# A change to a kernel

A Trainium2 kernel in Tile. Each change is traced through the code before it is run; then its result is given, and at the end why.

## The inputs

From the reference program:

~~~python
D_MODEL = 1024
BATCH = 1
SEQ = 512
DEPTH = 2
N_HEADS = 16
HEAD_DIM = D_MODEL // N_HEADS
HD = N_HEADS * HEAD_DIM
D_FF = ((8 * D_MODEL + 3 * 256 - 1) // (3 * 256)) * 256
PLE_DIM = 256
BLOCK_Q = 128
N_A = DEPTH // 2
N_B = DEPTH - N_A
EPS = 1e-6
kernel_name = 'yoco_stickbreak_fox_hybrid'
_drawn_inputs = setup_inputs
def setup_inputs(seed: int = 0) -> dict:
    key = jax.random.key(seed)
    ks = jax.random.split(key, 20)
    f32 = jnp.float32
    def w(k, shape, fan_in, extra=1.0):
        return jax.random.normal(k, shape, f32) * (fan_in ** -0.5) * extra
    def gain(k, shape):
        return 1.0 + 0.05 * jax.random.normal(k, shape, f32)
    res_scale = (2.0 * DEPTH) ** -0.5
    return {
        'x': jax.random.normal(ks[0], (BATCH, SEQ, D_MODEL), f32),
        'p': jax.random.normal(ks[1], (DEPTH, BATCH, SEQ, PLE_DIM), f32),
        'attn_norm_g': gain(ks[2], (DEPTH, D_MODEL)),
        'sb_w_qkv': w(ks[3], (N_A, D_MODEL, 3 * HD), D_MODEL),
        'sb_w_o': w(ks[4], (N_A, HD, D_MODEL), HD, res_scale),
        'shared_norm_g': gain(ks[5], (D_MODEL,)),
        'shared_w_kvf': w(ks[6], (D_MODEL, 2 * HD + N_HEADS), D_MODEL),
        'shared_b_f': 0.1 * jax.random.normal(ks[7], (N_HEADS,), f32),
        'shared_k_norm_g': gain(ks[8], (HEAD_DIM,)),
        'fox_w_q': w(ks[9], (N_B, D_MODEL, HD), D_MODEL),
        'fox_q_norm_g': gain(ks[10], (N_B, HEAD_DIM)),
        'fox_w_o': w(ks[11], (N_B, HD, D_MODEL), HD, res_scale),
        'ffn_norm_g': gain(ks[12], (DEPTH, D_MODEL)),
        'ffn_w_gu': w(ks[13], (DEPTH, D_MODEL, 2 * D_FF), D_MODEL),
        'ffn_w_d': w(ks[14], (DEPTH, D_FF, D_MODEL), D_FF, res_scale),
        'ple_norm_g': gain(ks[15], (DEPTH, D_MODEL)),
        'ple_w_gate': w(ks[16], (DEPTH, D_MODEL, D_MODEL), D_MODEL),
        'ple_w_proj': w(ks[17], (DEPTH, PLE_DIM, D_MODEL), PLE_DIM, res_scale),
    }
def setup_inputs(seed=0):
    import zlib
    import numpy as np
    out = dict(_drawn_inputs(seed))
    spreads = {}
    factors = {'attn_norm_g': 2.671,
     'shared_norm_g': 3.205,
     'shared_b_f': 5.806,
     'shared_k_norm_g': 8.0,
     'fox_q_norm_g': 6.839,
     'ple_norm_g': 8.0}
    for name, (base, spread) in spreads.items():
        noise = np.random.default_rng([zlib.crc32(name.encode()), seed]).standard_normal(out[name].shape)
        drawn = base * np.exp(spread * noise) if base else spread * noise
        out[name] = __import__('jax').numpy.asarray(drawn.astype(out[name].dtype))
    for name, factor in factors.items():
        out[name] = (out[name] * factor).astype(out[name].dtype)
    return out
~~~

## The kernel

This version passes the check below.

~~~python
from contextlib import ExitStack, nullcontext
import numpy as np
import concourse.bass as bass
import concourse.tile as tile
from concourse import mybir
from concourse.masks import make_identity
from concourse._compat import with_exitstack
F32 = mybir.dt.float32
F32R = mybir.dt.float32r
AF = mybir.ActivationFunctionType
ALU = mybir.AluOpType
PSUM = bass.MemoryType.PSUM
P = 128
S = 512
ND = 8
NF = 22
NH = 16
NP = 8
EPS = 1e-6
EXPLN = "natural_log_exp_and_others"
LASTS = [(0, 384), (384, 128)]
FULL = [(0, 512)]
G_ATTN = (0, 32)
G_FFN = (8, 40)
G_PLE = (16, 48)
G_SHARED = 24
C_KG, C_QG, C_BF = 56, 57, 58
NG = 60
WO_SPLIT = 4
I32 = mybir.dt.int32
BF16 = mybir.dt.bfloat16
def run(steps):
    while True:
        try:
            next(steps)
        except StopIteration as e:
            return e.value
class Filler:
    def __init__(self):
        self.queue = []
    def add(self, name, steps):
        self.queue.append((name, steps))
    def pump(self, n):
        while n > 0 and self.queue:
            try:
                next(self.queue[0][1])
                n -= 1
            except StopIteration:
                self.queue.pop(0)
                n -= 1
    def finish(self, name):
        while any(q[0] == name for q in self.queue):
            self.pump(1)
    def drain(self):
        while self.queue:
            self.pump(1)
@with_exitstack
def trunk(ctx, tc, xT, pT, small, wf, wall, out, dump=None):
    nc = tc.nc
    dump = dump or {}
    const = ctx.enter_context(tc.tile_pool(name="const", bufs=1))
    res = ctx.enter_context(tc.tile_pool(name="res", bufs=1))
    wpool = ctx.enter_context(tc.tile_pool(name="wpool", bufs=3))
    tp = ctx.enter_context(tc.tile_pool(name="tp", bufs=4))
    ppool = {}
    dpool = ctx.enter_context(tc.tile_pool(name="dpool", bufs=1, space=bass.MemoryType.DRAM))
    sm = const.tile([P, NG], F32, name="sm")
    nc.sync.dma_start(sm, small)
    h = []
    for k in range(ND):
        h.append(res.tile([P, S], F32, name=f"h{k}", tag=f"h{k}"))
    ident = const.tile([P, P], F32, name="ident")
    make_identity(nc, ident)
    identb = const.tile([P, P], BF16, name="identb")
    nc.vector.tensor_copy(identb, ident)
    masks = []
    for i, (op, fill) in enumerate(((ALU.is_gt, -1.0e30), (ALU.is_ge, 1.0e30))):
        mf = tp.tile([P, S], F32, name="mf", tag="ta")
        nc.gpsimd.memset(mf[:, :P], 0.0)
        nc.gpsimd.affine_select(out=mf[:, :P], in_=mf[:, :P], pattern=[[1, P]], compare_op=op,
                                fill=fill, base=0, channel_multiplier=-1)
        mb = const.tile([P, P], BF16, name=f"mask{i}")
        nc.vector.tensor_copy(mb, mf[:, :P])
        masks.append(mb)
    one = const.tile([P, 1], F32, name="one")
    nc.vector.memset(one, 1.0)
    gq8 = const.tile([P, 1], F32, name="gq8")
    nc.vector.tensor_scalar_mul(gq8, sm[:, C_QG:C_QG + 1], -0.125)
    def table(name):
        tc.keep_in_program_order(nc.scalar.preload_act_table_set(name))
    def minus(out, a, b):
        nc.vector.tensor_tensor(out, a, b.bitcast(F32), ALU.subtract)
    raws, units = {}, {}
    gains = {}
    state = {"unit": 0, "block": 0, "low": "vector"}
    NU = wall.shape[0]
    def fetch(u):
        raws[u] = wpool.tile([P, 1024], F32, name=f"raw{u}", tag="raw", bufs=2)
        nc.sync.dma_start(raws[u], wall[u])
    def load_unit(u):
        if u not in raws:
            fetch(u)
        raw = raws.pop(u)
        wh = wpool.tile([P, 1024], F32R, name=f"wh{u}", tag="wh", bufs=WBUFS)
        wl = wpool.tile([P, 1024], F32R, name=f"wl{u}", tag="wl", bufs=WBUFS)
        if u in gains:
            c0, nk = gains[u]
            n = 1024 // nk
            for k in range(nk):
                c, g = slice(k * n, (k + 1) * n), sm[:, c0 + k:c0 + k + 1]
                nc.scalar.activation(wh[:, c], raw[:, c], AF.Copy, scale=g)
                nc.vector.scalar_tensor_tensor(wl[:, c], raw[:, c], g, wh[:, c].bitcast(F32),
                                               ALU.mult, ALU.subtract)
        else:
            nc.scalar.copy(wh, raw)
            if state["low"] == "dma":
                nc.scalar.activation(wl, raw, AF.Copy, scale=-1.0)
                nc.gpsimd.dma_start(wl, wall[u], accum_op=ALU.add)
            else:
                minus(wl, raw, wh)
        units[u] = (wh, wl)
    def block(b, nb=1):
        u = b // 8
        while state["unit"] <= min(u + AHEAD, NU - 1):
            load_unit(state["unit"])
            state["unit"] += 1
        wh, wl = units[u]
        c = (b % 8) * P
        return wh[:, c:c + nb * P], wl[:, c:c + nb * P]
    def take(n):
        b = state["block"]
        state["block"] = b + n
        return b
    bh = [res.tile([P, ND, S], F32R, name=f"bh{i}", tag=f"bh{i}") for i in range(2)]
    bl = [res.tile([P, ND, S], F32R, name=f"bl{i}", tag=f"bl{i}") for i in range(2)]
    acc = res.tile([P, S], F32, name="acc")
    def emit_x(k, buf, gcol, square=True, c0=0, cn=S):
        c = slice(c0, c0 + cn)
        xh, xl, x = bh[buf][:, k, c], bl[buf][:, k, c], h[k][:, c]
        if gcol is None:
            nc.scalar.copy(xh, x)
            minus(xl, x, xh)
        else:
            g = sm[:, gcol + k:gcol + k + 1]
            nc.scalar.activation(xh, x, AF.Copy, scale=g)
            nc.vector.scalar_tensor_tensor(xl, x, g, xh.bitcast(F32), ALU.mult, ALU.subtract)
        if square:
            add_square(k, c0, cn)
    def add_square(k, c0=0, cn=S):
        c = slice(c0, c0 + cn)
        if k == 0:
            nc.scalar.activation(acc[:, c], h[k][:, c], AF.Square)
        else:
            sq = tp.tile([P, S], F32, name="sq", tag="ta")
            nc.scalar.activation(sq[:, :cn], h[k][:, c], AF.Square)
            nc.vector.tensor_tensor(acc[:, c], acc[:, c], sq[:, :cn], ALU.add)
    def newton(m, n, i):
        r = tp.tile([P, n], F32, name="r", tag=f"r{i}")
        u = tp.tile([P, n], F32, name="u", tag=f"u{i}")
        nc.vector.tensor_single_scalar(u.bitcast(I32), m.bitcast(I32), 1, op=ALU.arith_shift_right)
        nc.vector.tensor_scalar(r.bitcast(I32), u.bitcast(I32), -1.0, float(0x5F3759DF),
                                op0=ALU.mult, op1=ALU.add)
        for _ in range(3):
            nc.vector.tensor_tensor(u, r, r, ALU.mult)
            nc.vector.scalar_tensor_tensor(u, u, -0.5, m, ALU.mult, ALU.mult)
            nc.vector.scalar_tensor_tensor(r, u, 1.5, r, ALU.add, ALU.mult)
        return r
    def pin(mm, first):
        if first:
            tc.keep_in_program_order(mm)
    def norm_sums(pool=None, tag="d"):
        ps = (pool or ppool["d"]).tile([P, S], F32, name="ssq", tag=tag)
        for j in range(4):
            pin(nc.tensor.matmul(ps[:, j:j + 1], acc[:, j * P:(j + 1) * P], one, start=True, stop=True),
                j == 0)
        m = tp.tile([P, 4], F32, name="m", tag="m")
        nc.vector.tensor_scalar(m, ps[:, :4], 1.0 / 1024, EPS, op0=ALU.mult, op1=ALU.add)
        return m, newton(m, 4, 4)
    def norm_spread(r, pool, tag):
        pb = pool.tile([P, S], F32, name="pb", tag=tag)
        for j in range(4):
            pin(nc.tensor.matmul(pb[:, j * P:(j + 1) * P], r[:, j:j + 1].to_broadcast([P, P]), ident,
                                 start=True, stop=True), j == 0)
        rb = tp.tile([P, S], F32, name="rb", tag="rb", bufs=1)
        nc.scalar.copy(rb, pb)
        return rb
    def norm_bounce(r):
        row = dpool.tile([4, P], F32, name="row", tag="row", bufs=2)
        nc.sync.dma_start(row.rearrange("j p -> p j"), r)
        rb = tp.tile([P, S], F32, name="rb", tag="rb", bufs=1)
        nc.sync.dma_start(rb, row.rearrange("j p -> (j p)").unsqueeze(0).to_broadcast([P, S]))
        return rb
    def mm3(ps, wblk, xh, xl, first, last):
        wh, wl = wblk
        nc.tensor.matmul(ps, wh, xh, start=first, stop=False)
        nc.tensor.matmul(ps, wh, xl, start=False, stop=False)
        nc.tensor.matmul(ps, wl, xh, start=False, stop=last)
    def dense_steps(b0, xs, c0=0, cn=S):
        ps = ppool["d"].tile([P, S], F32, name="ps", tag="d")
        for i, (xh, xl) in enumerate(xs):
            mm3(ps[:, :cn], block(b0 + i), xh[:, c0:c0 + cn], xl[:, c0:c0 + cn],
                i == 0, i == len(xs) - 1)
            if i < len(xs) - 1:
                yield
        return ps
    def dense(*args):
        return run(dense_steps(*args))
    def operand(buf, ks=range(ND)):
        return [(bh[buf][:, k, :], bl[buf][:, k, :]) for k in ks]
    def grow(n, ps, c0=0, cn=S):
        nc.vector.tensor_tensor(h[n][:, c0:c0 + cn], h[n][:, c0:c0 + cn], ps[:, :cn], ALU.add)
    def ffn(layer, buf, g_next):
        last = layer == 1
        with tc.tile_pool(name=f"pf{layer}", bufs=8, space=PSUM, reuse_waits="tile") as ppool["d"], \
                tc.tile_pool(name=f"ffn{layer}", bufs=1, reuse_waits="tile") as fp, \
                tc.tile_pool(name=f"fft{layer}", bufs=2, reuse_waits="tile") as ft:
            NO = NF - ND
            eh = fp.tile([P, NO, S], F32R, name="eh")
            el = fp.tile([P, NO, S], F32R, name="el")
            acts = operand(1 - buf) + [(eh[:, f, :], el[:, f, :]) for f in range(NO)]
            xs = operand(buf)
            table("silu_and_others")
            rb = None
            waiting = []
            def gated():
                f, g, u = waiting.pop(0)
                s = ft.tile([P, S], F32, name="s", tag="s")
                nc.vector.tensor_tensor(s, g, rb, ALU.mult)
                nc.scalar.activation(s, s, AF.Silu)
                nc.vector.tensor_tensor(s, s, u, ALU.mult)
                nc.vector.tensor_tensor(s, s, rb, ALU.mult)
                ah, al = acts[f]
                nc.scalar.copy(ah, s)
                minus(al, s, ah)
            for f in range(NF):
                g = dense(take(8), xs)
                u = dense(take(8), xs)
                waiting.append((f, g, u))
                if f == 0:
                    m, r = norm_sums()
                elif f == 1:
                    rb = norm_bounce(r)
                    gated()
                    gated()
                else:
                    gated()
            table("sigmoid_and_others")
            pf = ft.tile([P, 2, S], F32, name="pf", tag="pf", bufs=1)
            ph = ft.tile([P, 2, S], F32R, name="ph", tag="ph", bufs=1)
            pl = ft.tile([P, 2, S], F32R, name="pl", tag="pl", bufs=1)
            nc.sync.dma_start(pf, pT[layer].rearrange("p (k s) -> p k s", k=2))
            nc.scalar.copy(ph, pf)
            minus(pl, pf, ph)
            for n in range(ND):
                grow(n, dense(take(NF), acts))
                emit_x(n, buf, G_PLE[layer])
            dumph(f"h_ffn{layer}")
            px = [(ph[:, k, :], pl[:, k, :]) for k in range(2)]
            tiles = [(n, 0, S) for n in range(ND)]
            tiles[-1:] = [(ND - 1, c0, cn) for c0, cn in LASTS]
            def gate():
                n, c0, cn, pp, pg = waiting.pop(0)
                s = ft.tile([P, S], F32, name="s", tag="s")
                nc.vector.tensor_tensor(s[:, :cn], pg[:, :cn], rb[:, c0:c0 + cn], ALU.mult)
                nc.scalar.activation(s[:, :cn], s[:, :cn], AF.Sigmoid)
                nc.vector.tensor_tensor(s[:, :cn], s[:, :cn], pp[:, :cn], ALU.mult)
                grow(n, s, c0, cn)
                if last:
                    nc.sync.dma_start(out[:, n * S + c0:n * S + c0 + cn], h[n][:, c0:c0 + cn])
                else:
                    emit_x(n, 1 - buf, g_next, True, c0, cn)
            blocks = [take(10) for n in range(ND)]
            for i, (n, c0, cn) in enumerate(tiles):
                if i == 0:
                    pp = dense(blocks[n], px, c0, cn)
                pg = dense(blocks[n] + 2, xs, c0, cn)
                if i > 0:
                    pp = dense(blocks[n], px, c0, cn)
                waiting.append((n, c0, cn, pp, pg))
                if i == 0:
                    m, r = norm_sums()
                elif i == 1:
                    rb = norm_bounce(r)
                    gate()
                    gate()
                else:
                    gate()
            dumph(f"h_ple{layer}")
    def dumph(name):
        if name in dump:
            for k in range(ND):
                nc.sync.dma_start(dump[name][:, k * S:(k + 1) * S], h[k])
    def attention(layer, buf):
        stick = layer == 0
        mask = masks[layer]
        xs = operand(buf)
        with tc.tile_pool(name=f"pa{layer}", bufs=1, space=PSUM, reuse_waits="tile") as pa, \
                tc.tile_pool(name=f"pz{layer}", bufs=ZB[layer], space=PSUM, reuse_waits="tile") as pz, \
                tc.tile_pool(name=f"pd{layer}", bufs=3, space=PSUM, reuse_waits="tile") as ppool["d"], \
                tc.tile_pool(name=f"at1{layer}", bufs=1, reuse_waits="tile") as a1, \
                tc.tile_pool(name=f"at2{layer}", bufs=2, reuse_waits="tile") as a2:
            w3h = a1.tile([P, 512], F32R, name="w3h")
            w3l = a1.tile([P, 512], F32R, name="w3l")
            w2h = a1.tile([P, 640], F32R, name="w2h")
            w2l = a1.tile([P, 640], F32R, name="w2l")
            w1h = a1.tile([P, 256], F32R, name="w1h")
            w1l = a1.tile([P, 256], F32R, name="w1l")
            nc.gpsimd.memset(w2h[:, 512:640].bitcast(F32), 0.0)
            nc.gpsimd.memset(w2l[:, 512:640].bitcast(F32), 0.0)
            vq = {}
            def by_token(xs, emit, halves=((0,), (1,))):
                b = take(16)
                for hs in halves:
                    pss = {t2: ppool["d"].tile([P, 2, 256], F32, name="psv", tag="d") for t2 in hs}
                    for k in range(ND):
                        wh, wl = block(b + 2 * k, 2)
                        for t2, ps in pss.items():
                            for st in range(2):
                                c = (t2 * 2 + st) * P
                                xh, xl = xs[k][0][:, c:c + P], xs[k][1][:, c:c + P]
                                first = k == 0 and st == 0
                                lastk = k == ND - 1 and st == 1
                                nc.tensor.matmul(ps[:, st], xh, wh, start=first, stop=False)
                                nc.tensor.matmul(ps[:, st], xh, wl, start=False, stop=False)
                                nc.tensor.matmul(ps[:, st], xl, wh, start=False, stop=lastk)
                        if k < ND - 1:
                            yield
                    for t2, ps in pss.items():
                        emit(t2 * 2, ps)
                    if hs[-1] == 0:
                        yield
            def value_tile(q):
                vq[q] = a2.tile([P, 4, 4, 2, 64], F32R, name="v", tag="v")
                return vq[q]
            def keep_values(v, r):
                def emit(t0, ps):
                    src = ps.rearrange("p s (a d) -> p s a d", a=4)
                    if r is None:
                        vh, vl = v[:, t0:t0 + 2, :, 0, :], v[:, t0:t0 + 2, :, 1, :]
                        nc.scalar.copy(vh, src)
                        minus(vl, src, vh)
                    else:
                        for st in range(2):
                            rc = r[:, t0 + st:t0 + st + 1]
                            vh, vl = v[:, t0 + st, :, 0, :], v[:, t0 + st, :, 1, :]
                            nc.scalar.activation(vh, src[:, st], AF.Copy, scale=rc)
                            nc.vector.scalar_tensor_tensor(vl, src[:, st], rc, vh.bitcast(F32),
                                                           ALU.mult, ALU.subtract)
                return emit
            def values(q, r):
                yield from by_token(xs, keep_values(value_tile(q), r))
            if stick:
                ys = operand(1 - buf)
                held = []
                run(by_token(ys, lambda t0, ps: held.append((t0, ps)), ((0, 1),)))
                m, r = norm_sums(pz, "z")
                keep = keep_values(value_tile(0), r)
                for t0, ps in held:
                    keep(t0, ps)
                v1 = by_token(ys, keep_values(value_tile(1), r))
                for _ in range(6):
                    next(v1)
                rb = norm_spread(r, pz, "z")
                run(v1)
                def normalise():
                    for k in range(ND):
                        y = tp.tile([P, S], F32, name="y", tag="ta")
                        nc.vector.scalar_tensor_tensor(
                            y, h[k], sm[:, G_ATTN[0] + k:G_ATTN[0] + k + 1], rb, ALU.mult, ALU.mult)
                        nc.scalar.copy(xs[k][0], y)
                        minus(xs[k][1], y, xs[k][0])
                        yield
                norm = normalise()
            oh, ol = bh[1 - buf], bl[1 - buf]
            if not stick:
                wfr = tp.tile([P, S], F32, name="wfr", tag="ta")
                nc.sync.dma_start(wfr[:, :P], wf)
                w3 = wfr[:, :P].rearrange("p (k n) -> p k n", k=8)
                nc.vector.tensor_tensor(
                    w3, w3, sm[:, G_SHARED:G_SHARED + 8].unsqueeze(2).to_broadcast([P, 8, 16]), ALU.mult)
                wfs = tp.tile([P, S], F32R, name="wfs", tag="ta")[:, :384].rearrange("p (k n) -> p k n", k=8)
                nc.gpsimd.memset(wfs.bitcast(F32), 0.0)
                nc.scalar.copy(wfs[:, :, :16], w3)
                minus(wfs[:, :, 32:48], w3, wfs[:, :, :16])
            def forget():
                fps = ppool["d"].tile([P, S], F32, name="fps", tag="d")
                for k in range(ND):
                    last = k == ND - 1
                    if not last:
                        nc.tensor.matmul(fps[:48], wfs[:, k, :], xs[k][0], start=k == 0, stop=False)
                    nc.tensor.matmul(fps[:16], wfs[:, k, :16], xs[k][1], start=False, stop=False)
                    if last:
                        nc.tensor.matmul(fps[:48], wfs[:, k, :], xs[k][0], start=False, stop=True)
                zf = tp.tile([P, S], F32, name="zf", tag="ta")
                nc.scalar.copy(zf[:16], fps[32:48])
                nc.vector.tensor_tensor(zf[:16], zf[:16], fps[:16], ALU.add)
                nc.vector.tensor_tensor(zf[:16], zf[:16], rb[:16], ALU.mult)
                nc.vector.tensor_scalar_add(zf[:16], zf[:16], sm[:16, C_BF:C_BF + 1])
                ef = tp.tile([P, S], F32, name="ef", tag="ta")
                nc.scalar.activation(ef[:16], zf[:16], AF.Abs)
                nc.scalar.activation(ef[:16], ef[:16], AF.Exp, scale=-1.0)
                nc.scalar.activation(ef[:16], ef[:16], AF.Ln, bias=1.0)
                nc.vector.scalar_tensor_tensor(zf[:16], zf[:16], 0.0, ef[:16], ALU.min, ALU.subtract)
                gex = tp.tile([P, S], F32, name="gex", tag="ta")[:16]
                nc.vector.tensor_tensor_scan(gex, zf[:16], zf[:16], 0.0, ALU.add, ALU.bypass)
                nc.vector.tensor_tensor(gex, zf[:16], gex, ALU.subtract)
                if "gex" in dump:
                    nc.sync.dma_start(dump["gex"], gex)
                gdram = dpool.tile([16, S], F32, name="gdram")
                nc.sync.dma_start(gdram, gex)
                return gdram
            dd = {}
            def put(p, qs, qsc, ks, ksc):
                qd = [a2.tile([P, S], F32R, name="qd", tag="qd", bufs=4) for _ in range(2)]
                kd = [a2.tile([P, S], F32R, name="kd", tag="kd", bufs=4) for _ in range(2)]
                ke = [a2.tile([P, S], F32R, name="ke", tag="ke", bufs=4) for _ in range(2)]
                mine = [slice(0, 64), slice(64, 128)]
                other = [slice(64, 128), slice(0, 64)]
                def sc(s, i):
                    return s if isinstance(s, float) else s[mine[i]]
                def split(hi, hp, lo, lp, x, scale):
                    for i in range(2):
                        nc.scalar.activation(hi[i][hp[i]], x[mine[i]], AF.Copy, scale=sc(scale, i))
                    for i in range(2):
                        nc.vector.scalar_tensor_tensor(lo[i][lp[i]], x[mine[i]], sc(scale, i),
                                                       hi[i][hp[i]].bitcast(F32), ALU.mult, ALU.subtract)
                def put_q(qs):
                    split(qd, mine, qd, other, qs, qsc)
                def put_k(ks):
                    split(ke, mine, kd, mine, ks, ksc)
                    for i in range(2):
                        for a, b in ((kd, ke), (ke, kd)):
                            nc.gpsimd.dma_start(a[i][other[i]].bitcast(F32), b[i][mine[i]].bitcast(F32))
                k = yield from ks
                put_k(k)
                yield
                q = yield from qs
                put_q(q)
                for i in range(2):
                    dd[2 * p + i] = (qd[i], kd[i], ke[i])
            def qk(p):
                kb, qb = take(8), take(8)
                yield from put(p, dense_steps(qb, xs), 0.125, dense_steps(kb, xs), 1.0)
            def raw_qk(p):
                kb, qb = take(8), take(8)
                def steps(b):
                    g = dense_steps(b, ys)
                    for i in range(ND):
                        try:
                            next(g)
                        except StopIteration as e:
                            ps = e.value
                        else:
                            if i % 4 == 2:
                                next(norm, None)
                            yield
                    t = tp.tile([P, S], F32, name="qk0", tag="ta")
                    nc.vector.tensor_tensor(t, ps, rb, ALU.mult)
                    next(norm, None)
                    return t
                yield from put(p, steps(qb), 0.125, steps(kb), 1.0)
                if p == RAW_PAIRS - 1:
                    run(norm)
            qn = {}
            tok = {"r": None}
            def group(g, before=None):
                for what in "qk":
                    t = a2.tile([P, 4, 256], F32, name="qn", tag="qn" + what, bufs=1)
                    qn[g, what] = t
                    def emit(t0, ps):
                        flat = ps.rearrange("p s (a d) -> p (s a) d", a=4)
                        sq = tp.tile([P, 8, 64], F32, name="sqn", tag="ta")
                        nc.scalar.activation(sq, flat, AF.Square)
                        mm = tp.tile([P, 8], F32, name="mm", tag="mm")
                        nc.vector.tensor_reduce(mm, sq, mybir.AxisListType.X, ALU.add)
                        m3 = mm.rearrange("p (s a) -> p s a", s=2)
                        nc.vector.scalar_tensor_tensor(
                            m3, m3, 1.0 / 64, tok["em"][:, t0:t0 + 2].unsqueeze(2).to_broadcast([P, 2, 4]),
                            ALU.mult, ALU.add)
                        r2 = tp.tile([P, 8], F32, name="r2", tag="r2")
                        u2 = tp.tile([P, 8], F32, name="u2", tag="u2")
                        nc.scalar.activation(r2, mm, AF.Ln)
                        nc.scalar.activation(r2, r2, AF.Exp, scale=-0.5)
                        nc.vector.tensor_tensor(u2, r2, r2, ALU.mult)
                        nc.vector.scalar_tensor_tensor(u2, u2, -0.5, mm, ALU.mult, ALU.mult)
                        nc.vector.scalar_tensor_tensor(r2, u2, 1.5, r2, ALU.add, ALU.mult)
                        nc.vector.tensor_tensor(
                            t[:, t0:t0 + 2].rearrange("p s (a d) -> p (s a) d", a=4), flat,
                            r2.unsqueeze(2).to_broadcast([P, 8, 64]), ALU.mult)
                    if what == "q" and before is not None:
                        held = []
                        yield from by_token(xs, lambda t0, ps: held.append((t0, ps)), ((0, 1),))
                        before()
                        for a in held:
                            emit(*a)
                    else:
                        yield from by_token(xs, emit)
                    if what == "q":
                        yield
            def expand(p):
                def turned(what):
                    def f():
                        ps = pz.tile([P, S], F32, name="qt", tag="n", bufs=1)
                        for st in range(4):
                            nc.tensor.transpose(ps[:, st * P:(st + 1) * P],
                                                qn[p // 2, what][:, st, (p % 2) * P:(p % 2 + 1) * P], ident)
                        return ps
                        yield
                    return f()
                yield from put(p, turned("q"), gq8, turned("k"), sm[:, C_KG:C_KG + 1])
            def scores(zt, c, n, d, j, s0):
                qd, kd, ke = d
                t = slice(j * P, (j + 1) * P)
                nc.tensor.matmul(zt[:, c:c + n], qd[:, t], ke[:, s0:s0 + n], start=True, stop=False)
                nc.tensor.matmul(zt[:, c:c + n], qd[:, t], kd[:, s0:s0 + n], start=False, stop=False)
                cm = c + j * P - s0
                nc.tensor.matmul(zt[:, cm:cm + P], identb, mask, start=False, stop=True)
            TILES = [[(0, 0, 512)], [(1, 0, 384)], [(2, 0, 256), (3, 256, 128)]]
            ww = {}
            def front(hd):
                d = dd.pop(hd)
                ws = {}
                if not stick:
                    gb = a2.tile([P, S], F32, name="gb", tag="gb")
                    nc.gpsimd.dma_start(gb, gdram[hd:hd + 1, :].to_broadcast([P, S]))
                for ti, segs in enumerate(TILES):
                    n = sum(sg[2] for sg in segs)
                    z = pz.tile([P, S], F32, name="z", tag="z")
                    if ti == 2:
                        scores(z, 128, 256, d, 3, 256)
                    scores(z, 0, segs[0][2], d, segs[0][0], segs[0][0] * P)
                    z = z[:, :n]
                    w = a2.tile([P, S], F32, name="w", tag="w", bufs=WB[layer])
                    if stick:
                        e = tp.tile([P, S], F32, name="e", tag="ta")
                        nc.scalar.activation(e[:, :n], z, AF.Sigmoid, scale=-1.0)
                        nc.scalar.activation(w[:, :n], z, AF.Sigmoid)
                        for j, c, m in segs:
                            nc.vector.tensor_tensor_scan(e[:, c:c + m], e[:, c:c + m], e[:, c:c + m], 1.0,
                                                         ALU.mult, ALU.bypass)
                            nc.vector.tensor_tensor(w[:, c + 1:c + m], w[:, c + 1:c + m],
                                                    e[:, c:c + m - 1], ALU.mult)
                    else:
                        mx = a2.tile([P, 4], F32, name="mx", tag="mx", bufs=4)
                        ns = len(segs)
                        for si, (j, c, m) in enumerate(segs):
                            nc.vector.tensor_tensor_reduce(
                                w[:, c:c + m], z[:, c:c + m], gb[:, j * P:], 1.0, 3.0e38,
                                ALU.add, ALU.min, mx[:, si:si + 1])
                        for si, (j, c, m) in enumerate(segs):
                            nc.scalar.activation(w[:, c:c + m], w[:, c:c + m], AF.Exp, scale=-1.0,
                                                 bias=mx[:, si:si + 1], accum_out=mx[:, 2 + si:3 + si])
                        nc.vector.reciprocal(mx[:, 2:2 + ns], mx[:, 2:2 + ns])
                        for si, (j, c, m) in enumerate(segs):
                            nc.scalar.activation(w[:, c:c + m], w[:, c:c + m], AF.Copy,
                                                 scale=mx[:, 2 + si:3 + si])
                    for j, c, m in segs:
                        ws[j] = (w, c)
                    if ti < 2:
                        yield
                ww[hd] = ws
            at = {}
            def back(hd):
                ws = ww.pop(hd)
                p, i = hd // 2, hd % 2
                if i == 0:
                    at[p] = a2.tile([P, S], F32, name="at", tag="at", bufs=1)
                po = pa.tile([P, S], F32, name="po", tag="v")
                v = vq[hd // 4]
                def blk(j, s):
                    w, c = ws[j]
                    return w[:, c + (s - j) * P:c + (s - j + 1) * P]
                groups = [
                    ([(j, 3) for j in range(4)], w3h, w3l, [(3, 0, 512)]),
                    ([(j, 2) for j in range(3)] + [(0, 0)], w2h, w2l, [(2, 0, 384), (0, 384, 256)]),
                    ([(0, 1), (1, 1)], w1h, w1l, [(1, 0, 256)]),
                ]
                def turn(gi):
                    blks, th, tl, uses = groups[gi]
                    n = len(blks) * P
                    pt = pa.tile([P, S], F32, name="pt", tag="t", bufs=TB[layer])
                    for bi, (j, s) in enumerate(blks):
                        nc.tensor.transpose(pt[:, bi * P:(bi + 1) * P], blk(j, s), ident)
                    nc.scalar.copy(th[:, :n], pt[:, :n])
                    minus(tl[:, :n], pt[:, :n], th[:, :n])
                def product(gi, low):
                    blks, th, tl, uses = groups[gi]
                    for s, c, m in uses:
                        vv = v[:, s, hd % 4].rearrange("p a d -> p (a d)")
                        nc.tensor.matmul(po[:, :m], vv, (tl if low else th)[:, c:c + m],
                                         start=gi == 0 and not low, stop=gi == 2 and low)
                turn(0)
                yield
                turn(1)
                yield
                product(0, False)
                yield
                turn(2)
                yield
                product(1, False)
                product(0, True)
                yield
                product(2, False)
                product(1, True)
                product(2, True)
                mine = slice(64 * i, 64 * i + 64)
                other = slice(64 - 64 * i, 128 - 64 * i)
                a = at[p]
                nc.scalar.copy(a[mine], po[other])
                nc.vector.tensor_tensor(a[mine], a[mine], po[mine], ALU.add)
                if i == 1:
                    nc.scalar.copy(oh[:, p, :], a)
                    minus(ol[:, p, :], a, oh[:, p, :])
            state["low"] = LOW[layer]
            fill = Filler()
            if stick:
                run(raw_qk(0))
            else:
                def sums():
                    m, tok["r"] = norm_sums()
                    tok["em"] = a1.tile([P, 4], F32, name="em")
                    nc.vector.tensor_scalar_mul(tok["em"], m, EPS)
                run(group(0, sums))
                rb = norm_bounce(tok["r"])
                run(expand(0))
                gdram = forget()
            for e in attn_order(layer)[3 if stick else 2:]:
                i = int(e[1:])
                fill.add(e, (raw_qk(i) if i < RAW_PAIRS else qk(i)) if e[0] == "p" else expand(i) if e[0] == "e" else
                         group(i) if e[0] == "g" else values(i, tok["r"]))
            def first_part():
                for n in range(ND):
                    ps = yield from dense_steps(take(WO_SPLIT), operand(1 - buf, range(WO_SPLIT)))
                    grow(n, ps)
                    yield
            run(front(0))
            with (tc.manual_schedule(engines={mybir.EngineType.PE}) if PIN[layer] else nullcontext()):
                for hd in range(NH):
                    if hd == 2 * WO_SPLIT:
                        fill.add("wo", first_part())
                    if hd + 1 < NH:
                        fill.finish(f"{'p' if stick else 'e'}{(hd + 1) // 2}")
                        f = front(hd + 1)
                    else:
                        f = iter(())
                    if hd % 4 == 0:
                        fill.finish(f"v{hd // 4}")
                    g = back(hd)
                    for what, n in STEPS[layer]:
                        next(f if what == "f" else g, None)
                        fill.pump(n)
                    run(g)
            fill.drain()
            state["low"] = "vector"
            if "o" in dump:
                nc.sync.dma_start(dump["o"].rearrange("p (k s) -> p k s", k=8), oh.bitcast(F32))
            late = operand(1 - buf, range(WO_SPLIT, NP))
            bs = [take(len(late)) for n in range(ND)]
            early = []
            for n in range(2):
                ps = ppool["d"].tile([P, S], F32, name="ps", tag="d")
                for i, (xh, xl) in enumerate(late[:-1]):
                    mm3(ps, block(bs[n] + i), xh, xl, i == 0, False)
                early.append(ps)
            for n in range(ND):
                if n < len(early):
                    ps = early[n]
                    mm3(ps, block(bs[n] + len(late) - 1), *late[-1], False, True)
                else:
                    ps = dense(bs[n], late)
                grow(n, ps)
                emit_x(n, buf, G_FFN[layer])
            dumph(f"h_att{layer}")
    for i, b in enumerate(unit_kinds(1)):
        if b is not None:
            gains[U_LAYER1 + i] = {"a0": (G_ATTN[1], 4), "a1": (G_ATTN[1] + 4, 4),
                                   "s0": (G_SHARED, 4), "s1": (G_SHARED + 4, 4)}[b]
    table("sigmoid_and_others")
    for k in range(ND):
        nc.sync.dma_start(h[k], xT[:, k * S:(k + 1) * S])
        if k in (0, 4):
            fetch(k // 4)
    for k in range(ND):
        emit_x(k, 1, G_ATTN[0], False)
        if k in (0, 4):
            load_unit(state["unit"])
            state["unit"] += 1
    for k in range(ND):
        add_square(k)
    attention(0, 0)
    ffn(0, 0, None)
    if "stop1" in dump:
        return
    table(EXPLN)
    attention(1, 1)
    ffn(1, 1, None)
AHEAD = 3
WBUFS = 4
LOW = ("vector", "vector")
ZB = (2, 1)
TB = (2, 2)
WB = (6, 4)
RAW_PAIRS = 2
PIN = (0, 0)
STEPS = [
    [("f", 1), ("f", 1), ("f", 2), ("g", 2), ("g", 1), ("g", 1), ("g", 1), ("g", 2), ("g", 1)],
    [("f", 1), ("f", 2), ("g", 2), ("f", 2), ("g", 1), ("g", 1), ("g", 1), ("g", 2), ("g", 2)],
]
def attn_order(layer):
    if layer == 0:
        return ["v0", "v1", "p0", "p1", "p2", "p3", "v2", "p4", "p5", "v3", "p6", "p7"]
    return ["g0", "e0", "v0", "e1", "g1", "e2", "v1", "e3", "g2", "e4", "v2", "e5", "g3", "e6", "v3", "e7"]
def unit_kinds(layer):
    r = []
    for e in attn_order(layer):
        r += {"v": ["s0", "s1"], "p": ["q", "k"], "g": ["a0", "a1", "s0", "s1"], "e": []}[e[0]]
    return r
U_ATT = 24 + 8
U_FFN = 44 + 22
U_PLE = 10
U_LAYER1 = U_ATT + U_FFN + U_PLE
def tiles(w):
    K, N = w.shape
    return w.reshape(K // P, P, N // P, P).transpose(0, 2, 1, 3)
def layout(i):
    f = {k: np.asarray(v) for k, v in i.items()}
    blocks = []
    def ntile(t, n):
        blocks.extend(t[k, n] for k in range(t.shape[0]))
    def attn(layer, wq, wk, wv, wo):
        tq, tk, tv, to = map(tiles, (wq, wk, wv, wo))
        for e in attn_order(layer):
            i = int(e[1:])
            for t in {"v": [tv], "g": [tq, tk]}.get(e[0], []):
                for k in range(ND):
                    blocks.extend((t[k, 2 * i], t[k, 2 * i + 1]))
            if e[0] == "p":
                ntile(tk, i)
                ntile(tq, i)
        for ks in (range(WO_SPLIT), range(WO_SPLIT, NP)):
            for n in range(ND):
                blocks.extend(to[k, n] for k in ks)
    for layer in range(2):
        if layer == 0:
            w = f["sb_w_qkv"][0]
            attn(0, w[:, :1024], w[:, 1024:2048], w[:, 2048:], f["sb_w_o"][0])
        else:
            w = f["shared_w_kvf"]
            attn(1, f["fox_w_q"][0], w[:, :1024], w[:, 1024:2048], f["fox_w_o"][0])
        tgu, td = tiles(f["ffn_w_gu"][layer]), tiles(f["ffn_w_d"][layer])
        for t in range(NF):
            ntile(tgu, t)
            ntile(tgu, NF + t)
        for n in range(ND):
            ntile(td, n)
        tg, tp = tiles(f["ple_w_gate"][layer]), tiles(f["ple_w_proj"][layer])
        for n in range(ND):
            ntile(tp, n)
            ntile(tg, n)
    wall = np.stack(blocks).reshape(-1, 8, P, P).transpose(0, 2, 1, 3).reshape(-1, P, 1024)
    def back(a, n):
        return a[::-1].T.reshape(n, P, S).transpose(1, 0, 2).reshape(P, n * S)
    def cols(g):
        return g.reshape(ND, P).T
    small = np.zeros((P, NG), np.float32)
    for l in range(2):
        for nm, c in (("attn_norm_g", G_ATTN), ("ffn_norm_g", G_FFN), ("ple_norm_g", G_PLE)):
            small[:, c[l]:c[l] + ND] = cols(f[nm][l])
    small[:, G_SHARED:G_SHARED + ND] = cols(f["shared_norm_g"])
    small[:, C_KG] = np.tile(f["shared_k_norm_g"], 2)
    small[:, C_QG] = np.tile(f["fox_q_norm_g"][0], 2)
    small[:NH, C_BF] = f["shared_b_f"]
    wfl = f["shared_w_kvf"][:, 2048:].reshape(ND, P, NH).transpose(1, 0, 2).reshape(P, ND * NH)
    c = np.ascontiguousarray
    return {
        "in_x_dram": c(back(f["x"][0], ND)),
        "in_p_dram": c(np.stack([back(f["p"][l, 0], 2) for l in range(2)])),
        "in_small_dram": small,
        "in_wf_dram": c(wfl),
        "in_w_dram": c(wall),
    }
def kernel(**inputs):
    import concourse.bacc as _bacc
    from concourse.bass_utils import run_bass_kernel_spmd as _run
    nc = _bacc.Bacc("TRN2", target_bir_lowering=False, num_devices=1)
    arrays = layout(inputs)
    args = [nc.dram_tensor(n, a.shape, mybir.dt.from_np(a.dtype), kind="ExternalInput").ap()
            for n, a in arrays.items()]
    o = nc.dram_tensor("out_0_dram", (P, ND * S), F32, kind="ExternalOutput").ap()
    with tile.TileContext(nc) as tc:
        trunk(tc, *args, o)
    r = _run(nc, [arrays], core_ids=[0])
    got = r.results[0]["out_0_dram"]
    return np.ascontiguousarray(
        got.reshape(P, ND, S).transpose(2, 1, 0).reshape(S, ND * P)[::-1])[None]
~~~

## The check

Each version is built for the chip and then run in the instruction-level simulator with its race detector on. The run must end, and the outputs must be finite and agree with the reference within bounds. A version can fail by a data race, a semaphore race, a deadlock, NaN or inf, wrong values, a read of memory that it has not written, or a refusal by the build. The simulator fills memory that was never written with NaN and refuses most reads of bytes that still belong to an earlier tile. Tile gives a tile its slot at its first write; tiles of one tag take their slots in the order in which the code first writes them, while other ready work may be reordered; a deadlock over slots is found when the kernel is built.

## Change 1, to the kernel above

~~~diff
--- before.py
+++ after.py
@@ -308,6 +308,7 @@
             nc.gpsimd.memset(w2h[:, 512:640].bitcast(F32), 0.0)
             nc.gpsimd.memset(w2l[:, 512:640].bitcast(F32), 0.0)
             vq = {}
+            tok = {}
             def by_token(xs, emit, halves=((0,), (1,))):
                 b = take(16)
                 for hs in halves:
@@ -335,42 +336,31 @@
             def keep_values(v, r):
                 def emit(t0, ps):
                     src = ps.rearrange("p s (a d) -> p s a d", a=4)
-                    if r is None:
-                        vh, vl = v[:, t0:t0 + 2, :, 0, :], v[:, t0:t0 + 2, :, 1, :]
-                        nc.scalar.copy(vh, src)
-                        minus(vl, src, vh)
-                    else:
-                        for st in range(2):
-                            rc = r[:, t0 + st:t0 + st + 1]
-                            vh, vl = v[:, t0 + st, :, 0, :], v[:, t0 + st, :, 1, :]
-                            nc.scalar.activation(vh, src[:, st], AF.Copy, scale=rc)
-                            nc.vector.scalar_tensor_tensor(vl, src[:, st], rc, vh.bitcast(F32),
-                                                           ALU.mult, ALU.subtract)
+                    for st in range(2):
+                        rc = r[:, t0 + st:t0 + st + 1]
+                        vh, vl = v[:, t0 + st, :, 0, :], v[:, t0 + st, :, 1, :]
+                        nc.scalar.activation(vh, src[:, st], AF.Copy, scale=rc)
+                        nc.vector.scalar_tensor_tensor(vl, src[:, st], rc, vh.bitcast(F32),
+                                                       ALU.mult, ALU.subtract)
                 return emit
             def values(q, r):
                 yield from by_token(xs, keep_values(value_tile(q), r))
             if stick:
-                ys = operand(1 - buf)
                 held = []
-                run(by_token(ys, lambda t0, ps: held.append((t0, ps)), ((0, 1),)))
+                run(by_token(xs, lambda t0, ps: held.append((t0, ps)), ((0, 1),)))
                 m, r = norm_sums(pz, "z")
+                tok["r"] = r
+                for sign in (1, -1):
+                    tok[sign] = a1.tile([P, 4], F32, name="rq")
+                    nc.vector.tensor_scalar_mul(tok[sign], r, sign * 0.125)
                 keep = keep_values(value_tile(0), r)
                 for t0, ps in held:
                     keep(t0, ps)
-                v1 = by_token(ys, keep_values(value_tile(1), r))
+                v1 = by_token(xs, keep_values(value_tile(1), r))
                 for _ in range(6):
                     next(v1)
                 rb = norm_spread(r, pz, "z")
                 run(v1)
-                def normalise():
-                    for k in range(ND):
-                        y = tp.tile([P, S], F32, name="y", tag="ta")
-                        nc.vector.scalar_tensor_tensor(
-                            y, h[k], sm[:, G_ATTN[0] + k:G_ATTN[0] + k + 1], rb, ALU.mult, ALU.mult)
-                        nc.scalar.copy(xs[k][0], y)
-                        minus(xs[k][1], y, xs[k][0])
-                        yield
-                norm = normalise()
             oh, ol = bh[1 - buf], bl[1 - buf]
             if not stick:
                 wfr = tp.tile([P, S], F32, name="wfr", tag="ta")
@@ -394,7 +384,7 @@
                 zf = tp.tile([P, S], F32, name="zf", tag="ta")
                 nc.scalar.copy(zf[:16], fps[32:48])
                 nc.vector.tensor_tensor(zf[:16], zf[:16], fps[:16], ALU.add)
-                nc.vector.tensor_tensor(zf[:16], zf[:16], rb[:16], ALU.mult)
+                nc.vector.tensor_tensor(zf[:16], zf[:16], tok["rb"][:16], ALU.mult)
                 nc.vector.tensor_scalar_add(zf[:16], zf[:16], sm[:16, C_BF:C_BF + 1])
                 ef = tp.tile([P, S], F32, name="ef", tag="ta")
                 nc.scalar.activation(ef[:16], zf[:16], AF.Abs)
@@ -407,7 +397,7 @@
                 if "gex" in dump:
                     nc.sync.dma_start(dump["gex"], gex)
                 gdram = dpool.tile([16, S], F32, name="gdram")
-                nc.sync.dma_start(gdram, gex)
+                nc.gpsimd.dma_start(gdram, gex)
                 return gdram
             dd = {}
             def put(p, qs, qsc, ks, ksc):
@@ -440,29 +430,13 @@
                     dd[2 * p + i] = (qd[i], kd[i], ke[i])
             def qk(p):
                 kb, qb = take(8), take(8)
-                yield from put(p, dense_steps(qb, xs), 0.125, dense_steps(kb, xs), 1.0)
-            def raw_qk(p):
-                kb, qb = take(8), take(8)
-                def steps(b):
-                    g = dense_steps(b, ys)
-                    for i in range(ND):
-                        try:
-                            next(g)
-                        except StopIteration as e:
-                            ps = e.value
-                        else:
-                            if i % 4 == 2:
-                                next(norm, None)
-                            yield
-                    t = tp.tile([P, S], F32, name="qk0", tag="ta")
+                def keys():
+                    ps = yield from dense_steps(kb, xs)
+                    t = tp.tile([P, S], F32, name="kr", tag="ta")
                     nc.vector.tensor_tensor(t, ps, rb, ALU.mult)
-                    next(norm, None)
                     return t
-                yield from put(p, steps(qb), 0.125, steps(kb), 1.0)
-                if p == RAW_PAIRS - 1:
-                    run(norm)
+                yield from put(p, dense_steps(qb, xs), 1.0, keys(), 1.0)
             qn = {}
-            tok = {"r": None}
             def group(g, before=None):
                 for what in "qk":
                     t = a2.tile([P, 4, 256], F32, name="qn", tag="qn" + what, bufs=1)
@@ -533,8 +507,10 @@
                     w = a2.tile([P, S], F32, name="w", tag="w", bufs=WB[layer])
                     if stick:
                         e = tp.tile([P, S], F32, name="e", tag="ta")
-                        nc.scalar.activation(e[:, :n], z, AF.Sigmoid, scale=-1.0)
-                        nc.scalar.activation(w[:, :n], z, AF.Sigmoid)
+                        for out, sign in ((e, -1), (w, 1)):
+                            for j, c, m in segs:
+                                nc.scalar.activation(out[:, c:c + m], z[:, c:c + m], AF.Sigmoid,
+                                                     scale=tok[sign][:, j:j + 1])
                         for j, c, m in segs:
                             nc.vector.tensor_tensor_scan(e[:, c:c + m], e[:, c:c + m], e[:, c:c + m], 1.0,
                                                          ALU.mult, ALU.bypass)
@@ -614,19 +590,20 @@
             state["low"] = LOW[layer]
             fill = Filler()
             if stick:
-                run(raw_qk(0))
+                run(qk(0))
             else:
                 def sums():
-                    m, tok["r"] = norm_sums()
+                    m, tok["r"] = norm_sums(pz, "z")
                     tok["em"] = a1.tile([P, 4], F32, name="em")
                     nc.vector.tensor_scalar_mul(tok["em"], m, EPS)
+                    tok["rb"] = norm_bounce(tok["r"])
+                    tok["g"] = forget()
                 run(group(0, sums))
-                rb = norm_bounce(tok["r"])
+                gdram = tok["g"]
                 run(expand(0))
-                gdram = forget()
             for e in attn_order(layer)[3 if stick else 2:]:
                 i = int(e[1:])
-                fill.add(e, (raw_qk(i) if i < RAW_PAIRS else qk(i)) if e[0] == "p" else expand(i) if e[0] == "e" else
+                fill.add(e, qk(i) if e[0] == "p" else expand(i) if e[0] == "e" else
                          group(i) if e[0] == "g" else values(i, tok["r"]))
             def first_part():
                 for n in range(ND):
@@ -657,7 +634,7 @@
             late = operand(1 - buf, range(WO_SPLIT, NP))
             bs = [take(len(late)) for n in range(ND)]
             early = []
-            for n in range(2):
+            for n in range(3):
                 ps = ppool["d"].tile([P, S], F32, name="ps", tag="d")
                 for i, (xh, xl) in enumerate(late[:-1]):
                     mm3(ps, block(bs[n] + i), xh, xl, i == 0, False)
@@ -681,7 +658,7 @@
         if k in (0, 4):
             fetch(k // 4)
     for k in range(ND):
-        emit_x(k, 1, G_ATTN[0], False)
+        emit_x(k, 0, G_ATTN[0], False)
         if k in (0, 4):
             load_unit(state["unit"])
             state["unit"] += 1
@@ -696,11 +673,10 @@
     ffn(1, 1, None)
 AHEAD = 3
 WBUFS = 4
-LOW = ("vector", "vector")
+LOW = ("dma", "vector")
 ZB = (2, 1)
 TB = (2, 2)
 WB = (6, 4)
-RAW_PAIRS = 2
 PIN = (0, 0)
 STEPS = [
     [("f", 1), ("f", 1), ("f", 2), ("g", 2), ("g", 1), ("g", 1), ("g", 1), ("g", 2), ("g", 1)],
~~~

### Trace

1. The hunks, in order.
 - `tok = {}` moves up, so both layers share the name within one `attention` call.
 - `keep_values` loses its `r is None` branch. Layer 0 projects from `xs`. Two `[P, 4]` tiles named `rq` come from pool `a1`. `normalise` and `ys` go.
 - `forget` multiplies by `tok["rb"]`, and the `gdram` store moves to the gpsimd queue.
 - `raw_qk` goes; `qk` scales keys by `rb` through a `ta` tile and queries by 1.0.
 - `front` runs its sigmoids segment by segment with `scale=tok[sign][:, j:j + 1]`.
 - `sums` takes its PSUM tile from `pz`, and the bounce and `forget` run inside it.
 - The early output tiles go from 2 to 3 in `pd`.
 - `emit_x` fills buffer 0 at the start; `LOW` becomes `("dma", "vector")`; `RAW_PAIRS` goes.

2. Buffers. `emit_x(k, 0, G_ATTN[0], False)` writes `bh[0]`, `bl[0]`, and `attention(0, 0)` has `xs = operand(0)`, so the first value matmuls read written bytes. `oh, ol = bh[1 - buf]` is buffer 1, first written by `back`, and `first_part` reads `operand(1)` after that. At the end `emit_x(n, buf, G_FFN[0])` overwrites buffer 0 once the projections have read it. This closes.

3. Arithmetic of layer 0. Now `xs` is h times gain, without the row norm. Is every factor restored once? Values take `r` per token through `rc`. Keys take `rb` in `keys`, where `rb` is spread by `norm_spread` before `run(qk(0))`. Queries keep no factor; the score tile has query tokens on partitions, as `qd[:, t]` is the stationary operand. Then `scale=tok[sign][:, j:j + 1]` gives r times 0.125 for token tile j, with the sign. In `norm_sums`, column j holds tokens j*128 to j*128+127, which matches. The mask entry -1e30 stays hugely negative under a positive scale. The values agree.

4. Operand legality in `front`. A `[P, 1]` SBUF scale on a ScalarE activation reading PSUM is a form that the Trainium skill's ScalarE page gives ("`[128,1]` per-partition pointer operands"). For tile 2, segments (2, 0, 256) and (3, 256, 128) cover the 384 columns that the scans read. The name `out` is local to `front`, so the kernel's `out` is untouched. This closes.

5. The two `rq` tiles. The lines are:
 `for sign in (1, -1):`
 `tok[sign] = a1.tile([P, 4], F32, name="rq")`
 `nc.vector.tensor_scalar_mul(tok[sign], r, sign * 0.125)`
 The pool is `tile_pool(name=f"at1{layer}", bufs=1, ...)`. No tag and no `bufs` is passed. Do the two tiles share a tag? Same tag means sharing the pool's slots, and a default tag follows the variable or given name; both calls stand on one line, with one name. Whichever of the two supplies the tag, it is equal for both trips. The code elsewhere uses `name=f"mask{i}"` in a `bufs=1` pool where two tiles must persist. So there is one slot for two tiles.

6. Slot trips. Trip 1: sign 1, `tok[1]` takes the only slot at its first write. Trip 2: sign -1, the write of `tok[-1]` needs a slot, so it needs `tok[1]` released. The release depends on all accessors of `tok[1]`.

7. Accessors of `tok[1]`. In `front`, `for out, sign in ((e, -1), (w, 1))` reads `tok[-1]` and then `tok[1]`, for each segment of each tile, heads 0 to 15. The last reader of `tok[1]` is head 15, tile 2, j = 3. Could reordering let all the sign 1 sigmoids run first and free the slot? Layer 0 has `ZB[0]` = 2 slots of `z`. The `z` tile of head 0, tile 0 is read by the sign -1 sigmoid, which needs `tok[-1]` written; the same holds for head 0, tile 1. Neither `z` is released, so the `z` of head 0, tile 2 gets no slot, and its scores and its sign 1 sigmoid cannot be scheduled. `tok[1]` therefore keeps pending readers, its slot is not freed, and `tok[-1]` is never written.

8. The cycle: write of `tok[-1]` ← release of `tok[1]` ← `w` sigmoid of head 0 tile 2 ← a free `z` slot ← `e` sigmoid of head 0 tile 0 ← write of `tok[-1]`. It has no branch that depends on timing. A slot cycle is found when the kernel is built.

9. Remaining: `LOW` "dma". `wl` gets -raw rounded to float32r, then the accumulating DMA adds `wall[u]`, leaving the low part against the rounded `wh`. It is issued from gpsimd, where the Trainium skill's DMA page puts both accumulate and cast. The accumulate reads `wl` after the activation's write, a dependency on one tile that Tile orders. No fault shows here.

10. Layer 1 `sums`. When it is called, `held` has two `psv` tiles out of three in `pd`. `norm_sums(pz, "z")` takes the single `z` slot of layer 1, released after `m`. `forget` then takes the third `pd` slot with `fps`, released by `zf`. `tok["rb"]` is set before `forget` reads it, and `wfs` is written earlier. `gdram = tok["g"]` is assigned before `front(0)`. This closes.

11. Three early tiles. `pd` has 3 slots, and the next `dense` comes at n = 3, after `grow(0)`. The late blocks start on a unit boundary, so n = 2 uses unit u+1 and asks for loads through u+4, whose slot is that of unit u with `WBUFS` = 4. Unit u is still read by the last `mm3` of n = 0 and n = 1. Those matmuls need neither u+4 nor n = 2's result, only `late[-1]`, whose copies are traced earlier. The slot comes free, so there is no cycle here.

12. Weighing. The arithmetic and buffer swap hold up, and the accumulate path and early tiles show no fault. The one certain fault is the single `a1` slot shared by `tok[1]` and `tok[-1]`, both needed through all 16 heads. It is met in layer 0 on every schedule, before anything could run. The forecast is a deadlock over slots, reported during the build.

Verdict before the run: it deadlocks (chance of passing: 4 in 100).

### Result

The version deadlocked.

~~~text
DeadlockException: Deadlock detected!
Tile rq_329 (needed by I-330, InstTensorScalarPtr from kernel.py::355) is waiting for a slot of tag 'rq' (without tag= or offset=, a tile's tag is its name) of pool 'at10' (bufs=1); all of that tag's slots are held by rq_327.
Tile z_570 (needed by I-571, InstMatmult from kernel.py::488) is waiting for a slot of tag 'z' (without tag= or offset=, a tile's tag is its name) of pool 'pz0' (bufs=2); all of that tag's slots are held by z_550, z_560.
Tile ps_944 (needed by I-952, InstMatmult from kernel.py::195) is waiting for a slot of tag 'd' of pool 'pd0' (bufs=3); all of that tag's slots are held by ps_603, ps_755, ps_845.
Tile qd_749 (needed by I-925, InstActivation from kernel.py::413) is waiting for a slot of tag 'qd' (without tag= or offset=, a tile's tag is its name) of pool 'at20' (bufs=4); all of that tag's slots are held by qd_466, qd_467, qd_597, qd_598.
Tile wh14_1021 (needed by I-1023, InstTensorCopy from kernel.py::115) is waiting for a slot of tag 'wh' of pool 'wpool' (bufs=4); all of that tag's slots are held by wh10_697, wh11_758, wh12_848, wh13_947.
Tile wl14_1022 (needed by I-1024, InstActivation from kernel.py::117) is waiting for a slot of tag 'wl' of pool 'wpool' (bufs=4); all of that tag's slots are held by wl10_698, wl11_759, wl12_849, wl13_948.
Tile raw16_1156 (needed by I-1157, InstDMACopy from kernel.py::99) is waiting for a slot of tag 'raw' of pool 'wpool' (bufs=2); all of that tag's slots are held by raw14_1019, raw15_1104.
If the tiles on a line above must be live at the same time, raise bufs= for their tag or give some of them another tag.
  line 766, in kernel: with tile.TileContext(nc) as tc:
~~~

## Trying a fix

Steps 5 to 8 found this fault. `rq_329` is `tok[-1]`, waiting in pool `at10` (bufs=1) behind `rq_327`, which is `tok[1]`; `z_550` and `z_560` fill the two `z` slots. The lines for `ps`, `qd`, `wh`, `wl` and `raw` are likely backlog. Both `rq` tiles need slots.

~~~diff
--- before.py
+++ after.py
@@ -352,5 +352,5 @@
                 tok["r"] = r
                 for sign in (1, -1):
-                    tok[sign] = a1.tile([P, 4], F32, name="rq")
+                    tok[sign] = a1.tile([P, 4], F32, name="rq", tag="rq", bufs=2)
                     nc.vector.tensor_scalar_mul(tok[sign], r, sign * 0.125)
                 keep = keep_values(value_tile(0), r)
~~~

With two slots, both scale tiles are written before any sigmoid and stay live through head 15, so the `z` slots drain. The cost is 16 more data bytes per partition before padding. What the deadlock hid is now met: the accumulating weight loads of layer 0, `fps` as third `pd` tile beside two held ones, and three early output tiles. Each closes on reading; the accumulate into float32r is the least certain. Chance of passing: 87 in 100.

The patched version passed the check.

The run confirms that two slots for `rq` cure the deadlock. The patch cures the fault, gives up only one more small slot in `a1`, and keeps all of the change. A distinct tag or name per sign on the same line would do as well. The passing run met the accumulating loads, `fps` inside `sums` and the three early tiles together, and none was run apart from the others; the patched version was not run on a chip.

## Why change 1 failed

The deciding rule is Tile's, and the message prints it: "without tag= or offset=, a tile's tag is its name". Tiles of one tag share that tag's slots, and a slot is freed only after the last use of the tile that holds it, so two tiles need two slots when a remaining use of the first depends on the write of the second, here through the `z` slots (step 8). Before the change layer 0 had no such scale tiles: its sigmoids took only constant scales.

On a chip. The build stops while the instructions are being ordered, so no program exists and nothing reaches a chip.

The trace in hindsight. Steps 5 to 8 decided it. Step 5 left open whether a variable or the given name supplies the tag; the message settles that it is the name.

Step 11 holds at "Unit u is still read by the last `mm3` of n = 0 and n = 1". Late groups have 4 blocks and a unit has 8, so n = 0 and n = 1 fill unit u, and n = 2 begins unit u+1. Its load through u+4 does need unit u's slot, but those matmuls wait only on `late[-1]`. The patched version keeps the three early tiles and `("dma", "vector")`, and its pass bears out, for the check, the readings of steps 9 to 11.

To carry over. Where a loop creates tiles that must live together, check that each has its own tag or that `bufs` covers them; without `tag=` or `offset=`, a tile's tag is its name, so a constant name in a `bufs=1` pool gives one slot unless the tile passes its own `bufs`.
